# A change to a kernel

A Trainium2 kernel in raw Bass for eight cores. Each change is traced through the code before it is run; then its result is given, and at the end why.

## The inputs

From the reference program:

~~~python
D_MODEL = 1024
BATCH = 16
SEQ = 2048
DEPTH = 2
N_META = 16
POOL_WINDOWS = (2, 4, 8, 16)
POOL_GROUP = 128
POOL_WIDTH = POOL_GROUP * len(POOL_WINDOWS)
N_HEADS = 16
QK_NOPE = 64
QK_ROPE = 32
V_DIM = 64
Q_RANK = 256
KV_RANK = 128
QK_DIM = QK_NOPE + QK_ROPE
ATT_WIDTH = N_HEADS * V_DIM
SM_SCALE = QK_DIM ** -0.5
ROPE_THETA = 10000.0
Q_BLOCK = 128
D_FF = -(-8 * D_MODEL // (3 * 256)) * 256
NORM_EPS = 1e-6
MASK_VALUE = -1e30
IN_SIZES = (POOL_WIDTH, Q_RANK, KV_RANK, QK_ROPE, D_MODEL, D_MODEL)
D_IN = POOL_WIDTH + Q_RANK + KV_RANK + QK_ROPE + 2 * D_MODEL
IN_OFFSETS = (POOL_WIDTH,
              POOL_WIDTH + Q_RANK,
              POOL_WIDTH + Q_RANK + KV_RANK,
              POOL_WIDTH + Q_RANK + KV_RANK + QK_ROPE,
              POOL_WIDTH + Q_RANK + KV_RANK + QK_ROPE + D_MODEL)
kernel_name = "hybrid_pool_mla_gated_block"
def setup_inputs(seed: int = 0) -> dict:
    key = jax.random.key(seed)
    ks = jax.random.split(key, 20)
    def w(k, shape, fan_in):
        return jax.random.normal(k, shape, jnp.float32) * (fan_in ** -0.5)
    def gain(k, shape):
        return 1.0 + 0.05 * jax.random.normal(k, shape, jnp.float32)
    return {
        "x": jax.random.normal(ks[0], (BATCH, SEQ, D_MODEL), jnp.float32),
        "meta_tokens": jax.random.normal(ks[1], (N_META, D_MODEL), jnp.float32),
        "norm_mix_g": gain(ks[2], (DEPTH, D_MODEL)),
        "w_in": w(ks[3], (DEPTH, D_MODEL, D_IN), D_MODEL),
        "pool_w": w(ks[4], (DEPTH, len(POOL_WINDOWS), POOL_GROUP, POOL_GROUP), POOL_GROUP),
        "pool_scale": gain(ks[5], (DEPTH, POOL_WIDTH)),
        "q_norm_g": gain(ks[6], (DEPTH, Q_RANK)),
        "kv_norm_g": gain(ks[7], (DEPTH, KV_RANK)),
        "w_uq": w(ks[8], (DEPTH, Q_RANK, N_HEADS * QK_DIM), Q_RANK),
        "w_ukv": w(ks[9], (DEPTH, KV_RANK, N_HEADS * (QK_NOPE + V_DIM)), KV_RANK),
        "w_pa": w(ks[10], (DEPTH, POOL_WIDTH, D_MODEL), POOL_WIDTH),
        "w_pb": w(ks[11], (DEPTH, ATT_WIDTH, D_MODEL), ATT_WIDTH),
        "w_o": w(ks[12], (DEPTH, D_MODEL, D_MODEL), D_MODEL),
        "norm_ffn_g": gain(ks[13], (DEPTH, D_MODEL)),
        "w_gate": w(ks[14], (DEPTH, D_MODEL, D_FF), D_MODEL),
        "w_up": w(ks[15], (DEPTH, D_MODEL, D_FF), D_MODEL),
        "w_down": w(ks[16], (DEPTH, D_FF, D_MODEL), D_FF),
        "final_norm_g": gain(ks[17], (D_MODEL,)),
    }
~~~

## The kernel

This version passes the check below. Parts that the changes do not touch are left out, as marked.

~~~python
import collections
import numpy as np
from contextlib import ExitStack
import concourse.bass as bass
import concourse.mybir as mybir
from concourse.bass_utils import run_bass_kernel_spmd
F32 = mybir.dt.float32
BF16 = mybir.dt.bfloat16
AF = mybir.ActivationFunctionType
ALU = mybir.AluOpType
D = 1024
KC = 8
NM = 16
SEQ = 2048
L = NM + SEQ
LP = 17 * 128
NS = 2
NCORES = 8
DEPTH = 2
# ... lines 20 to 25 left out
NT_LAYER = 34
TW = 4096
KT = [(128 * i, 128) for i in range(17)]
T512 = [(0, 512), (512, 512), (1024, 512), (1536, 512), (2048, 16)]
QB = [(0, 512), (512, 512), (1024, 512), (1536, 512), (2048, 16)]
VW = 66
BLK = 344
NB = 6
# ... lines 34 to 37 left out
SM_GMIX, SM_GFFN, SM_PSC, SM_QG, SM_KVG, SM_GFIN, SM_N = 0, 8, 16, 20, 22, 23, 31
# ... lines 39 to 41 left out
def blocks_of(t0, n):
    return range(t0 // BLK, (min(t0 + n, L) - 1) // BLK + 1)
PASSES = [(0, (0, 1)), (0, (2, 3, 4)), (1, tuple(range(5))), (2, tuple(range(5))), (3, tuple(range(5)))]
VISITS = [(p, n, hd, qbs) for p, (n, qbs) in enumerate(PASSES) for hd in range(NH)]
def attention_tiles():
    tiles, spans = [], []
    for v, (p, n, hd, qbs) in enumerate(VISITS):
        begin = len(tiles)
        for qb in qbs:
            q0, qn = QB[qb]
            if qn == 16:
                tiles.append((v, qb, None, True, True))
            else:
                nk = (q0 + qn) // 128
                tiles += [(v, qb, ki, ki == 0, ki == nk - 1) for ki in range(nk)]
        spans.append((begin, len(tiles)))
    return tiles, spans
TILES, TILE_SPAN = attention_tiles()
def key_parts(v):
    return (0, 1) if VISITS[v][3] == (0, 1) else (0, 1, 2, 3, 4)
# ... lines 62 to 67 left out
class Plan:
# ... lines 69 to 91 left out
    def count(self):
        self.nth, self.nth_of = {}, {}
        kinds, of = collections.Counter(), collections.Counter()
        for st in self.steps:
            kinds[st[0]] += 1
            of[st[:2]] += 1
            assert st not in self.nth, st
            self.nth[st] = kinds[st[0]]
            self.nth_of[st] = of[st[:2]]
    @staticmethod
    def weight_order():
        order = [(0, TW, ("z", 1, 0, NB - 1, 3)), (3, TW, ("u", 0, 3, 1))]
        for k, (s, l, sp) in enumerate(SPANS):
            base = l * NT_LAYER
            order += [(base + 4 + j, 3072, ("pb", k, j, 1)) for j in range(KC)]
            order += [(base + 12 + i, TW, ("wo", k, 1, 4 * i + 3)) for i in range(2)]
            order += [(base + 14 + i, TW, ("fu", k, 2 * i + 1, 1)) for i in range(FC // 2)]
            order += [(base + 25 + m, FC * 128, ("dn", k, m, 1)) for m in range(KC)]
            if k + 1 < len(SPANS):
                order.append((SPANS[k + 1][1] * NT_LAYER + 3, TW, ("u", k + 1, 3, 1)))
            if l + 1 < DEPTH:
                order.append((base + NT_LAYER, TW, ("z", s, l + 1, 2 * sp + 1, 3)))
        return order
    def place_weights(self):
        ends = [LAT_ENDS, -1, -1]
        self.buffer, self.before, self.turn_of = [0], [None], [1]
# ... lines 118 to 135 left out
    def take(self, idx, name, most=3):
        t = self.taken
        assert self.weights[t][0] == idx, (t, self.weights[t], idx)
        self.taken += 1
        self.ask(t + most)
        assert self.asked > t
        self.tile_of[name] = t
    def emit(self, step):
        assert step not in self.emitted, step
# ... lines 145 to 163 left out
        for cost, st in steps:
# ... lines 165 to 168 left out
        t, cost, st = self.lanes[lane].popleft()
# ... lines 170 to 214 left out
                hold = 0.0
                x = fill[j]
                j += 1
                done_f += x[0]
            x[1]()
            c = x[2] if len(x) > 2 else x[0]
            if c:
                self.passed(c)
    def projections(self, v):
        p, n, hd, qbs = VISITS[v]
# ... lines 225 to 237 stand in the diff
            if i == 1 and len(value_parts(v)) == 1:
                out.append(v_unit(0))
            if i >= 2 and len(value_parts(v)) == 3:
                out.append(v_unit(i - 2))
        return out
    def attention(self, v0, v1, ahead, drain):
        def score(t):
            b = (0, 1, 2, 7)[self.sring % (4 if self.deep else 3)]
            self.sring += 1
            self.in_bank(b, ("score", t))
            self.emit(("score", t))
        def values(t):
            v, qb, ki, first, final = TILES[t]
            hd = VISITS[v][2]
# ... lines 252 to 256 left out
            if final:
                self.emit(("finish", v, qb))
                if hd % 2 == 1:
# ... lines 260 to 269 left out
        def step(t):
            later(t - LAG + 1)
            if t < TILE_SPAN[v1 - 1][1]:
                score(t)
# ... lines 274 to 280 left out
        def tile_cost(t):
            v, qb, ki, first, final = TILES[t]
            return 17 * 27.0 if ki is None else mm_ns(1, 512 - max(0, ki * 128 - QB[qb][0]))
        def value_cost(t):
            v, qb, ki, first, final = TILES[t]
            return 17 * 29.0 if ki is None else 29.0 * (4 - max(0, ki - QB[qb][0] // 128))
        units = []
        for v in range(v0, v1):
            begin, end = TILE_SPAN[v]
# ... lines 290 to 295 left out
            assert not nxt
# ... lines 297 to 311 left out
    def latents(self, s, l, i, split):
# ... lines 313 to 321 left out
        def q_norm():
            if split:
                self.emit(("zsq", s, l, i, 2))
            self.group("qn", s, l, i)
            soon("q", [(590.0, ("cq", s, l, i, j)) for j in range(2)])
        def k_norm():
            self.group("kn", s, l, i)
            soon("k", [(590.0, ("ck", s, l, i)), (2100.0, ("rope", s, l, i))])
# ... lines 330 to 346 left out
    def first_alone(self, count):
        do = self.emit
# ... lines 349 to 369 left out
        do(("wa", 0, 0))
        do(("wa", 1, 1))
# ... lines 372 to 512 left out
    def turn_units(self, k):
        s, l, sp = SPANS[k]
        last = l == DEPTH - 1
        do = self.emit
# ... lines 517 to 535 left out
        u0, t0 = self.latents(s, l + 1, 2 * sp, False)
        u1, t1 = self.latents(s, l + 1, 2 * sp + 1, False)
        return (u[:1] + tile + u[1:3] + nrm[:1] + u[3:4] + nrm[1:] + u[4:] + ready(0) + u0 + t0 + ready(1) + u1 + t1
# ... lines 539 to 566 left out
    def query_blocks(i):
        return [qb for qb, (q0, qn) in enumerate(QB) if q0 < (i + 1) * BLK and q0 + qn > i * BLK]
# ... lines 569 to 617 left out
    def normed(self, e, b):
        return self.nth[("nrm", b, e, KC - 1)]
class Engine:
    def __init__(self, eng):
        self.do = eng
        self.seen = {}
    def wait_ge(self, sem, value):
        if self.seen.get(sem.name, 0) < value:
            self.seen[sem.name] = value
            self.do.wait_ge(sem, value)
def masked(qb, ki):
    return ki is None or ki * 128 >= QB[qb][0]
def build_program():
    nc = bass.Bass("TRN2", target_bir_lowering=False)
    dram = lambda n, s, d, k: nc.dram_tensor(n, s, d, kind=k).ap()
    xT = dram("xT", [NS, D, SEQ], F32, "ExternalInput")
    metaT = dram("metaT", [128, KC * NM], F32, "ExternalInput")
    wst = dram("wst", [DEPTH * NT_LAYER, 128, TW], F32, "ExternalInput")
    smalls_d = dram("smalls", [128, DEPTH * SM_N], F32, "ExternalInput")
    poolw_d = dram("poolw", [DEPTH, 4, 128, 128], F32, "ExternalInput")
    rope_d = dram("rope", [128, L], F32, "ExternalInput")
# ... lines 639 to 641 left out
    hS = dram("hS", [NS, NB, 128, KC * BLK], F32, "Internal")
    nS = dram("nS", [NS * DEPTH, NB, 128, KC * BLK], BF16, "Internal")
    bS = dram("bS", [NS * DEPTH, 128, KC, L], BF16, "Internal")
    fS = dram("fS", [DEPTH, KC, 128, 512], BF16, "Internal")
    P = Plan()
    use, nth, nth_of = P.use, P.nth, P.nth_of
    mask_nth = {}
    for st in P.steps:
        if st[0] == "score" and masked(*TILES[st[1]][1:3]):
            mask_nth[st[1]] = len(mask_nth) + 1
    ffn_order = [st[1:] for st in P.steps if st[0] == "ff"]
# ... lines 653 to 659 stand in the diff
        sems = lambda n, k: [sem("%s%d" % (n, i)) for i in range(k)]
        rope = sbt("rope", [128, L], F32)
        ones = sbt("ones", [128, 128], BF16)
        ident = sbt("ident", [128, 128], BF16)
        meta = sbt("meta", [128, KC * NM], F32)
        meta3 = meta[:, :].rearrange("p (c t) -> p c t", c=KC)
        smalls = sbt("smalls", [128, DEPTH * SM_N], F32)
        invc = sbt("invc", [128, 64], F32)
        WB = [sbt("wb%d" % i, [128, TW], BF16) for i in range(3)]
        WA = [sbt("wa%d" % i, [128, 1536], BF16) for i in range(2)]
        cqn_t = [sbt("cqn%d" % s, [128, 2 * L], BF16) for s in range(NS)]
# ... lines 671 to 677 stand in the diff
        PT = [sbt("pt%d" % i, [128, 512], BF16) for i in range(NPT)]
        rc = [sbt("rc%d" % i, [128, 4], F32) for i in range(2)]
        bp_t = sbt("bp", [128, 17 * 128], BF16)
        bp = bp_t[:, :].rearrange("p (k d) -> p k d", k=17)
        bst = [sbt("bst%d" % i, [128, 512], BF16) for i in range(2)]
        h_t = sbt("h", [128, 2 * KC * BLK], F32)
        h = h_t[:, :].rearrange("p (b c t) -> p b c t", b=2, c=KC)
        hn_t = sbt("hn", [128, 2 * KC * BLK], BF16)
        hn = hn_t[:, :].rearrange("p (b c t) -> p b c t", b=2, c=KC)
        bx_t = sbt("bx", [128, 2 * KC * BLK], BF16)
        bx = bx_t[:, :].rearrange("p (b c t) -> p b c t", b=2, c=KC)
        reg = sbt("act", [128, FC * SPAN], BF16)
# ... lines 690 to 696 left out
        U = reg[:, 32 * BLK:32 * BLK + 4 * UW].rearrange("p (g t) -> p g t", g=4)
        halo = sbt("halo", [128, 64], BF16)
        halo3 = halo[:, :].rearrange("p (g t) -> p g t", g=4)
        wsl = sbt("wsl", [128, 4], F32)
        nx_t = sbt("nx", [128, 2 * KC * BLK], BF16)
        nx = nx_t[:, :].rearrange("p (b c t) -> p b c t", b=2, c=KC)
        rstd = [sbt("rstd%d" % i, [128, BLK], F32) for i in range(2)]
        eab = [sbt("eab%d" % i, [128, 2 * BLK], F32) for i in range(2)]
        sg = [sbt("sg%d" % i, [128, BLK], F32) for i in range(2)]
        zb_t = sbt("zb", [128, 4 * BLK], F32)
        zb = zb_t[:, :].rearrange("p (c t) -> p c t", c=4)
# ... lines 708 to 715 stand in the diff
        h_in, hn_in, bx_in, x_in = sems("h_in", 2), sems("hn_in", 2), sems("bx_in", 2), sems("x_in", 4)
        meta_in, smalls_in, rope_in = sem("meta_in"), sem("smalls_in"), sem("rope_in")
        invc_in, ident_in, poolw_in = sem("invc_in"), sem("ident_in"), sems("poolw_in", DEPTH)
        wpa_in, fold_scaled, fold_stored = sems("wpa_in", DEPTH), sem("fold_scaled"), sems("fold_stored", DEPTH)
        n_stored, h_stored, b_stored = sems("n_stored", 2), sems("h_stored", 2), sems("b_stored", 2)
        init_done, meta_done, kr_done, rc_done = sem("init_done"), sem("meta_done"), sem("kr_done"), sem("rc_done")
        nrm_done, cq_done, ck_done = sem("nrm_done"), sem("cq_done"), sem("ck_done")
        rt_done, rope_done = sem("rt_done"), sem("rope_done")
        halo_done, scan_done, fix_done, pool_done = sem("halo_done"), sem("scan_done"), sem("fix_done"), sem("pool_done")
        merged_done = sem("merged_done")
# ... lines 726 to 729 left out
        def full(name):
            b, u = use[name]
            return ps_full[b], u
        def out(name):
            b, u = use[name]
            return ps_out[b], u
# ... lines 736 to 748 left out
        def q_done(s, l, t0, w):
            return cq_done, nth[("cq", s, l, blocks_of(t0, w)[-1], 1)]
        def kv_done(s, l, t0, w):
            return ck_done, nth[("ck", s, l, blocks_of(t0, w)[-1])]
# ... lines 753 to 758 left out
        def _(eng):
            pe = Engine(eng)
            def chain(o, pairs):
                for i, (a, c) in enumerate(pairs):
                    ins = pe.do.matmul(o, a, c, start=i == 0, stop=i == len(pairs) - 1)
                return ins
            for st in P.steps:
                kind = st[0]
                if st in use:
                    bank, turn = use[st]
                    ps = PS[bank]
                    pe.wait_ge(ps_out[bank], turn - 1)
                if kind in "qkv":
                    _, v, i = st
# ... lines 773 to 816 stand in the diff
                    t = st[1]
                    v, qb, ki, first, final = TILES[t]
                    f = v % 2
                    q0, qn = QB[qb]
                    bank, turn = use[("pv", v, qb)]
                    pt = PT[t % NPT]
                    if first:
                        pe.wait_ge(ps_out[bank], turn - 1)
                    if masked(qb, ki):
                        pe.wait_ge(mask_done, mask_nth[t])
                    else:
                        pe.wait_ge(*out(("score", t)))
                    if ki is None:
                        pe.wait_ge(*out(("v", v, 2)))
                        for i in range(17):
                            kn = KT[i][1]
                            ins = pe.do.matmul(PS[bank][0:16, 0:65], pt[0:kn, i * 16:(i + 1) * 16], Vh[f][0:kn, i, 0:65],
                                               start=i == 0, stop=i == 16)
                    else:
                        if ki % 8 == 0:
                            pe.wait_ge(*out(("v", v, ki // 8)))
                        s0 = max(0, ki - q0 // 128)
                        for u in range(s0, 4):
                            ins = pe.do.matmul(PS[bank][:, u * 65:(u + 1) * 65], pt[:, (u - s0) * 128:(u - s0 + 1) * 128],
                                               Vh[f][:, ki, 0:65], start=first and u == s0, stop=final and u == 3)
                    if final:
                        ins.then_inc(ps_full[bank], 1)
                elif kind == "turn":
# ... lines 845 to 847 left out
                    if qb == 4:
                        ins = pe.do.matmul(ps[:, 0:16], bp[0:16, 16, :], ident[0:16, 0:16], start=True, stop=True)
                    else:
                        for u in range(4):
                            ins = pe.do.matmul(ps[:, u * 128:(u + 1) * 128], bp[:, qb * 4 + u, :], ident[:, :],
                                               start=True, stop=True)
                    ins.then_inc(ps_full[bank], 1)
                elif kind == "sum":
                    _, e, b = st
                    pe.wait_ge(init_done, 1)
                    pe.wait_ge(sq_done, nth[("sq", b, e, KC - 1)])
                    chain(ps[:, :BLK], [(ones[:, :], nx[:, b, m, :]) for m in range(KC)]).then_inc(ps_full[bank], 1)
                elif kind == "z":
# ... lines 861 to 865 left out
                    chain(ps[:, :BLK], [(wv[:, c, j * 128:(j + 1) * 128], nx[:, i % 2, c, :])
                                        for c in range(KC)]).then_inc(ps_full[bank], 1)
                elif kind == "qn":
                    _, s, l, i = st
                    if ("zsq", s, l, i, 1) in nth:
                        pe.wait_ge(zsq_done, nth[("zsq", s, l, i, 1)])
# ... lines 872 to 874 left out
                    chain(ps[:, :BLK], [(ones[:, :], sqq[0][:, :]), (ones[:, :], sqq[1][:, :])]).then_inc(ps_full[bank], 1)
                elif kind == "kn":
                    _, s, l, i = st
                    if ("zsq", s, l, i, 2) in nth:
                        pe.wait_ge(zsq_done, nth[("zsq", s, l, i, 2)])
                    else:
                        pe.wait_ge(*out(("z", s, l, i, 2)))
                    chain(ps[:, :BLK], [(ones[:, :], sqq[2][:, :])]).then_inc(ps_full[bank], 1)
                elif kind == "u":
# ... lines 884 to 888 left out
                    chain(ps[:, :BLK], [(wv[:, c, g * 128:(g + 1) * 128], hn[:, b, c, :])
                                        for c in range(KC)]).then_inc(ps_full[bank], 1)
                elif kind == "fold":
# ... lines 892 to 894 left out
                    chain(ps[:, :], [(poolw[:, l, g, :], wpa[l][:, g, half * 512:(half + 1) * 512])]).then_inc(ps_full[bank], 1)
                elif kind in ("ga", "gb", "pa", "pb"):
# ... lines 897 to 899 left out
                    if kind in ("ga", "gb"):
                        wv = wt[:, 0:2048].rearrange("p (w k c) -> p w k c", w=2, k=8)[:, 0 if kind == "ga" else 1]
                        pe.wait_ge(hn_in[b], 16 * nth_of[("ld_n", b, k)])
                        ins = chain(ps[:, :BLK], [(wv[:, c, :], hn[:, b, c, :]) for c in range(8)])
                    elif kind == "pa":
                        wv = wt[:, 3072:3584].rearrange("p (k c) -> p k c", k=4)
                        pe.wait_ge(pool_done, nth[("pool", k, 3)])
                        ins = chain(ps[:, :BLK], [(wv[:, c, :], yT[:, c, b * BLK:(b + 1) * BLK]) for c in range(4)])
                    else:
                        wv = wt[:, 2048:3072].rearrange("p (k c) -> p k c", k=8)
                        pe.wait_ge(bx_in[b], 16 * nth_of[("ld_b", b, k)])
                        ins = chain(ps[:, :BLK], [(wv[:, c, :], bx[:, b, c, :]) for c in range(8)])
                    ins.then_inc(ps_full[bank], 1)
                elif kind == "wo":
# ... lines 914 to 917 left out
                    pe.wait_ge(merged_done, nth[("pb", k, KC - 1, b)])
                    chain(ps[:, :BLK], [(wv[:, c, m % 4 * 128:(m % 4 + 1) * 128], merged[:, c, b * BLK:(b + 1) * BLK])
                                        for c in range(KC)]).then_inc(ps_full[bank], 1)
                elif kind in ("fg", "fu"):
# ... lines 922 to 926 left out
                    chain(ps[:, :BLK], [(wv[:, i, :], hn[:, b, i, :]) for i in range(KC)]).then_inc(ps_full[bank], 1)
                elif kind == "dn":
# ... lines 929 to 933 left out
                    chain(ps[:, :BLK], [(wv[:, c, :], actT[:, c, b * BLK:(b + 1) * BLK])
                                        for c in range(FC)]).then_inc(ps_full[bank], 1)
        @block.scalar
        def _(eng):
            act = Engine(eng)
            stored = [0, 0]
            def fn(o, i, f, **kw):
                return act.do.activation(out=o, in_=i, func=f, **kw)
            for st in P.steps:
# ... lines 943 to 945 left out
                    ps = PS[bank]
                if kind == "st_n":
                    stored[st[1]] += 1
                elif kind == "score":
                    t = st[1]
                    v, qb, ki, first, final = TILES[t]
                    cols = 272 if ki is None else QB[qb][1] - max(0, ki * 128 - QB[qb][0])
                    act.wait_ge(*full(st))
                    fn(PT[t % NPT][:, :cols], ps[:, :cols], AF.Exp, scale=SM_SCALE).then_inc(ps_out[bank], 1)
                elif kind == "k" and on_act(st):
# ... lines 956 to 962 stand in the diff
                    act.wait_ge(*full(st))
                    fn(Vh[v % 2][:, 8 * i:8 * i + cnt, 0:64], ps[:, :cnt * 64].rearrange("p (k d) -> p k d", k=cnt),
                       AF.Copy).then_inc(ps_out[bank], 1)
                elif kind == "turn" and on_act(st):
                    _, r, v, qb = st
                    qn = QB[qb][1]
                    act.wait_ge(b_stored[r], 16 * (nth_of[st] - 1))
                    act.wait_ge(*full(st))
                    fn(bst[r][:, :qn], ps[:, :qn], AF.Copy).then_inc(ps_out[bank], 1)
                elif kind == "sq":
# ... lines 973 to 977 left out
                    else:
# ... lines 979 to 984 left out
                            act.wait_ge(h_in[b], 16 * nth_of[("ld_m", b, s, i)])
                        if i >= 2:
                            act.wait_ge(*full(("z", s, 0, i - 2, 3)))
                        elif s == 1:
                            act.wait_ge(*full(("z", 0, 0, NB - 2 + i, 3)))
                    act.wait_ge(n_stored[b], 16 * stored[b])
                    fn(nx[:, b, m, :], h[:, b, m, :], AF.Square).then_inc(sq_done, 1)
                elif kind in ("sum", "qn", "kn"):
                    if kind == "sum":
                        r, n, done = rstd[st[2]], D, rstd_done
# ... lines 995 to 1000 stand in the diff
                elif kind == "z":
                    _, s, l, i, j = st
                    if j < 3 and ("zsq", s, l, i, 0) not in nth:
                        act.wait_ge(*((cq_done, nth[("cq", s, l, i, 0)] - 1) if j < 2 else (ck_done, nth[("ck", s, l, i)] - 1)))
                        act.wait_ge(*full(st))
                        fn(zb[:, j, :], ps[:, :BLK], AF.Copy)
                        fn(sqq[j][:, :], ps[:, :BLK], AF.Square).then_inc(ps_out[bank], 1)
                elif kind == "zsq":
                    _, s, l, i, j = st
                    act.wait_ge(*out(("z", s, l, i, j)))
                    fn(sqq[j][:, :], zb[:, j, :], AF.Square).then_inc(zsq_done, 1)
                elif kind == "u":
                    _, k, g, b = st
                    if k:
                        act.wait_ge(pool_done, nth[("pool", k - 1, g)])
                    act.wait_ge(*full(st))
                    lo = 16 + b * BLK
                    fn(U[:, g, lo:lo + BLK], ps[:, :BLK], AF.Copy).then_inc(ps_out[bank], 1)
                elif kind in ("ga", "gb"):
                    _, k, j, b = st
                    s, l, sp = SPANS[k]
                    if j:
                        act.wait_ge(merged_done, nth[("pb", k, j - 1, b)])
                    else:
                        if k:
                            act.wait_ge(merged_done, nth[("pb", k - 1, KC - 1, b)])
                        if b == 0 and wsum_of(k) == 1:
                            act.wait_ge(pool_done, nth[("pool", k, 3)])
                    act.wait_ge(*full(st))
                    o = 0 if kind == "ga" else BLK
                    fn(eab[b][:, o:o + BLK], ps[:, :BLK], AF.Tanh, scale=0.5).then_inc(ps_out[bank], 1)
                elif kind == "ft":
                    _, k, c, b = st
                    z = nth[("ff", k, c, b)] - 1
                    if z >= 2:
                        act.wait_ge(*out(("fu",) + ffn_order[z - 2]))
                    act.wait_ge(*full(("fg", k, c, b)))
                    fn(sg[z % 2][:, :], PS[use[("fg", k, c, b)][0]][:, :BLK], AF.Tanh, scale=0.5).then_inc(ft_done, 1)
        @block.vector
        def _(eng):
            dve = Engine(eng)
            def tt(o, a, c, op):
                return dve.do.tensor_tensor(out=o, in0=a, in1=c, op=op)
            def stt(o, a, s, c, op0, op1):
                return dve.do.scalar_tensor_tensor(out=o, in0=a, scalar=s, in1=c, op0=op0, op1=op1)
# ... lines 1046 to 1054 stand in the diff
                kind = st[0]
                if st in use:
                    bank, turn = use[st]
                    ps = PS[bank]
                if kind == "ld_x":
                    c = st[1]
                    dve.wait_ge(meta_in, 16)
                    copy(h[:, 0, c:c + 2, 0:NM], meta3[:, c:c + 2, :]).then_inc(meta_done, 1)
                elif kind == "meta":
                    _, b, k = st
                    if k == "lat":
                        dve.wait_ge(nrm_done, P.normed(("mix", 0, NB - 2), 0))
                    else:
                        dve.wait_ge(*h_loaded(k, 0))
                    copy(h[:, 0, :, 0:NM], meta3).then_inc(meta_done, 1)
                elif kind == "kr":
                    v = st[1]
                    p, n, hd, qbs = VISITS[v]
# ... lines 1073 to 1081 stand in the diff
                    dve.wait_ge(rope_in, 16)
                    dve.wait_ge(*full(st))
                    copy(QhT[v % 2][0:64, t0:t0 + w], ps[0:64, :w])
                    tt(QhT[v % 2][64:128, t0:t0 + w], ps[64:128, :w], rope[64:128, t0:t0 + w],
                       ALU.mult).then_inc(ps_out[bank], 1)
                elif kind == "k" and not on_act(st):
# ... lines 1088 to 1094 stand in the diff
                    dve.wait_ge(*full(st))
                    copy(Vh[v % 2][:, 8 * i:8 * i + cnt, 0:64],
                         ps[:, :cnt * 64].rearrange("p (k d) -> p k d", k=cnt)).then_inc(ps_out[bank], 1)
                elif kind == "turn" and not on_act(st):
                    _, r, v, qb = st
                    qn = QB[qb][1]
                    dve.wait_ge(b_stored[r], 16 * (nth_of[st] - 1))
                    dve.wait_ge(*full(st))
                    copy(bst[r][:, :qn], ps[:, :qn]).then_inc(ps_out[bank], 1)
                elif kind == "finish":
                    _, v, qb = st
# ... lines 1106 to 1108 left out
                    dve.wait_ge(*full(("pv", v, qb)))
                    if qb == 4:
                        dve.do.reciprocal(out=rc[r][0:16, 0:1], in_=PS[bank][0:16, 64:65]).then_inc(rc_done, 1)
                        dve.wait_ge(rc_done, nth[st])
                        ins = dve.do.tensor_scalar(out=bp[0:16, 16, o:o + 64], in0=PS[bank][0:16, 0:64],
                                                   scalar1=rc[r][0:16, 0:1], scalar2=None, op0=ALU.mult)
                    else:
                        v = PS[bank][:, 0:260].rearrange("p (u d) -> p u d", u=4)
                        dve.do.reciprocal(out=rc[r][:, :], in_=v[:, :, 64]).then_inc(rc_done, 1)
                        dve.wait_ge(rc_done, nth[st])
                        ins = tt(bp[:, qb * 4:qb * 4 + 4, o:o + 64], v[:, :, 0:64],
                                 rc[r][:, :].unsqueeze(2).broadcast_to([128, 4, 64]), ALU.mult)
                    ins.then_inc(ps_out[bank], 1)
                elif kind == "nrm":
                    _, b, e, c = st
                    if e[0] == "mix":
                        dst, g = nx, sm(0, SM_GMIX + c)
                    elif e[0] == "ffn":
                        dst, g = hn, sm(SPANS[e[1]][1], SM_GFFN + c)
                    else:
                        l = SPANS[e[1]][1]
                        dst, g = (h, sm(l, SM_GFIN + c)) if l == DEPTH - 1 else (nx, sm(l + 1, SM_GMIX + c))
                    dve.wait_ge(smalls_in, 16)
                    dve.wait_ge(rstd_done, nth[("sum", e, b)])
                    stt(dst[:, b, c, :], h[:, b, c, :], g, rstd[b][:, :], ALU.mult, ALU.mult).then_inc(nrm_done, 1)
# ... lines 1134 to 1139 stand in the diff
                        dve.wait_ge(*full(st))
                        copy(zb[:, j, :], ps[:, :BLK]).then_inc(ps_out[bank], 1)
                elif kind == "cq":
                    _, s, l, i, j = st
                    dve.wait_ge(rq_done, nth[("qn", s, l, i)])
                    stt(cqn[s][:, j, i * BLK:(i + 1) * BLK], zb[:, j, :], sm(l, SM_QG + j), rq[:, :],
                        ALU.mult, ALU.mult).then_inc(cq_done, 1)
                elif kind == "ck":
                    _, s, l, i = st
                    dve.wait_ge(rk_done, nth[("kn", s, l, i)])
                    stt(ckvn[s][:, i * BLK:(i + 1) * BLK], zb[:, 2, :], sm(l, SM_KVG), rk[:, :],
                        ALU.mult, ALU.mult).then_inc(ck_done, 1)
                elif kind == "rope":
                    _, s, l, i = st
# ... lines 1154 to 1159 stand in the diff
                    tt(kr[64 * s:64 * s + 32, t0:t0 + BLK], rt[0], rt[1], ALU.add)
                    tt(kr[64 * s + 32:64 * s + 64, t0:t0 + BLK], rt[0], rt[1], ALU.add).then_inc(rope_done, 1)
                elif kind == "halo":
                    k = st[1]
                    if k:
                        dve.wait_ge(*full(("dn", k - 1, KC - 1, 1)))
                    if SPANS[k][2] == 0:
                        for g in range(4):
                            dve.do.memset(U[:, g, 0:16], 0.0)
                        dve.do.memset(wsl[:, :], 0.0).then_inc(halo_done, 1)
                    else:
                        for g in range(4):
                            ins = copy(U[:, g, 0:16], halo3[:, g, :])
                        ins.then_inc(halo_done, 1)
                elif kind == "scan":
# ... lines 1175 to 1177 left out
                    dve.wait_ge(pool_done, nth[("pool", k, g)] - 1)
# ... lines 1179 to 1182 left out
                elif kind == "pool":
                    _, k, g = st
                    ws, wnd = wsum[wsum_of(k)], POOL_W[g]
                    dve.wait_ge(scan_done, nth[("scan", k, g)])
                    copy(wsl[:, g:g + 1], ws[:, SPAN - 1:SPAN])
# ... lines 1188 to 1191 left out
                    copy(halo3[:, g, :], U[:, g, UW - 16:UW])
                    stt(yT[:, g, :], ws, 1.0 / wnd, U[:, g, 16:UW], ALU.mult, ALU.subtract).then_inc(pool_done, 1)
                elif kind == "fold_w":
# ... lines 1195 to 1197 left out
                    for g in range(4):
                        ins = dve.do.tensor_scalar(out=poolw[:, l, g, :], in0=poolw[:, l, g, :], scalar1=sm(l, SM_PSC + g),
                                                   scalar2=None, op0=ALU.mult)
                    ins.then_inc(fold_scaled, 1)
                elif kind == "fold":
                    _, l, g, half = st
                    dve.wait_ge(*full(st))
                    copy(folded[l][:, 4 * half:4 * half + 4, g, :],
                         ps[:, :].rearrange("p (j n) -> p j n", j=4)).then_inc(ps_out[bank], 1)
                elif kind == "pa":
                    _, k, j, b = st
                    dve.wait_ge(*out(("ga", k, j, b)))
                    dve.wait_ge(*full(st))
                    stt(eab[b][:, 0:BLK], eab[b][:, 0:BLK], 1.0, ps[:, :BLK], ALU.add, ALU.mult).then_inc(ps_out[bank], 1)
                elif kind == "pb":
                    _, k, j, b = st
                    dve.wait_ge(*out(("gb", k, j, b)))
                    dve.wait_ge(*full(st))
                    stt(eab[b][:, BLK:], eab[b][:, BLK:], 1.0, ps[:, :BLK], ALU.add, ALU.mult).then_inc(ps_out[bank], 1)
# ... lines 1217 to 1221 left out
                elif kind == "wo":
                    _, k, b, m = st
                    dve.wait_ge(*h_loaded(k, b))
                    if ("meta", 0, k) in nth:
                        dve.wait_ge(meta_done, 4 + nth[("meta", 0, k)])
                    dve.wait_ge(*full(st))
                    stt(h[:, b, m, :], ps[:, :BLK], 0.5, h[:, b, m, :], ALU.mult, ALU.add).then_inc(ps_out[bank], 1)
                elif kind == "fp":
                    _, k, c, b = st
                    z = nth[("ff", k, c, b)] - 1
                    bank, turn = use[("fg", k, c, b)]
                    dve.wait_ge(ft_done, nth[("ft", k, c, b)])
                    stt(sg[z % 2][:, :], sg[z % 2][:, :], 1.0, PS[bank][:, :BLK], ALU.add, ALU.mult).then_inc(ps_out[bank], 1)
                elif kind == "ff":
                    _, k, c, b = st
                    z = nth[st] - 1
                    bank, turn = use[("fu", k, c, b)]
                    dve.wait_ge(*full(("fu", k, c, b)))
                    dve.wait_ge(*out(("fg", k, c, b)))
                    tt(actT[:, c, b * BLK:(b + 1) * BLK], sg[z % 2][:, :], PS[bank][:, :BLK],
                       ALU.mult).then_inc(ps_out[bank], 1)
                elif kind == "dn":
                    _, k, m, b = st
                    dve.wait_ge(*full(st))
                    stt(h[:, b, m, :], ps[:, :BLK], 0.5, h[:, b, m, :], ALU.mult, ALU.add).then_inc(ps_out[bank], 1)
        @block.gpsimd
        def _(eng):
            pool = Engine(eng)
            for st in P.steps:
# ... lines 1251 to 1253 left out
                elif kind == "w":
                    _, i, t = st
                    idx, w, _ = P.weights[t]
                    if P.before[t] is not None:
                        pool.wait_ge(*full(P.weights[P.before[t]][2]))
                    pool.do.dma_start(out=WB[i][:, :w], in_=wst[idx, :, :w]).then_inc(w_in[i], 16)
# ... lines 1260 to 1263 left out
                elif kind == "wa":
                    _, i, g = st
                    p, n, hd, qbs = VISITS[4 * g]
# ... lines 1267 to 1269 left out
                    elif g >= 2:
                        pool.wait_ge(*full(final_projection(4 * (g - 2) + 3)))
                    t = g % 4
                    pool.do.dma_start(out=WA[i][:, :], in_=wst[l * NT_LAYER + 1 + t // 2, :, t % 2 * 1536:(t % 2 + 1) * 1536]
# ... lines 1274 to 1276 left out
                elif kind == "fold_ld":
                    for l in range(DEPTH):
                        pool.do.dma_start(out=poolw[:, l], in_=poolw_d[l].rearrange("g d c -> d g c")).then_inc(poolw_in[l], 16)
                    for l in range(DEPTH):
                        pool.do.dma_start(out=(hn_t, bx_t)[l][:, 0:TW], in_=wst[l * NT_LAYER + 33]).then_inc(wpa_in[l], 16)
                elif kind == "score":
                    t = st[1]
                    v, qb, ki, first, final = TILES[t]
                    if masked(qb, ki):
                        m0, mw = (256, 16) if ki is None else (0, 128)
                        ap = PT[t % NPT][:, m0:m0 + mw]
                        pool.wait_ge(*out(st))
                        pool.do.affine_select(out=ap, in_=ap, pattern=[[1, mw]], compare_op=ALU.is_ge, fill=0.0, base=0,
                                              channel_multiplier=-1).then_inc(mask_done, 1)
        @block.sync
        def _(eng):
            sp_ = Engine(eng)
            def load_x(b, s, i):
                lo, hi = block_cols(i)
                xs = xT[s].rearrange("(c p) t -> p c t", p=128)
                return sp_.do.dma_start(out=h[:, b, :, lo - i * BLK:], in_=xs[:, :, lo - NM:hi - NM])
            sp_.do.dma_start(out=meta[:, :], in_=metaT).then_inc(meta_in, 16)
            for st in P.steps:
                kind = st[0]
                if kind == "consts":
                    if st[1] == 0:
                        sp_.do.dma_start(out=smalls[:, :], in_=smalls_d).then_inc(smalls_in, 16)
                    elif st[1] == 1:
                        sp_.do.dma_start(out=rope[:, :], in_=rope_d).then_inc(rope_in, 16)
# ... lines 1306 to 1328 left out
                elif kind == "ld_n":
# ... lines 1330 to 1332 left out
                    if k:
                        sp_.wait_ge(*full(("fu", k - 1, FC - 1, b)))
                    else:
                        sp_.wait_ge(*full(("fold", 0, 3, 1)))
                    sp_.do.dma_start(out=hn_t[:, b * KC * BLK:(b + 1) * KC * BLK], in_=nS[l * NS + s, 2 * sp + b]).then_inc(hn_in[b], 16)
                elif kind == "ld_b":
# ... lines 1339 to 1344 left out
                    if k:
                        sp_.wait_ge(*full(("pb", k - 1, KC - 1, b)))
                    else:
                        sp_.wait_ge(*full(("fold", 1, 3, 1)))
# ... lines 1349 to 1358 left out
                elif kind == "st_o":
# ... lines 1360 to 1362 left out
                    lo, hi = block_cols(i)
                    os_ = outT[s].rearrange("(c p) t -> p c t", p=128)
                    sp_.wait_ge(nrm_done, P.normed(("out", k, b), b))
                    sp_.do.dma_start(out=os_[:, :, lo - NM:hi - NM], in_=h[:, b, :, lo - i * BLK:]).then_inc(h_stored[b], 16)
# ... lines 1367 to 1371 left out
                elif kind == "turn":
                    _, r, v, qb = st
                    n, c = VISITS[v][1], VISITS[v][2] // 2
                    q0, qn = QB[qb]
                    sp_.wait_ge(*out(st))
                    sp_.do.dma_start(out=bS[n, :, c, q0:q0 + qn], in_=bst[r][:, :qn]).then_inc(b_stored[r], 16)
# ... lines 1378 to 1380 left out
def _ktile(W, cols):
    K = W.shape[0]
    kc = K // 128
    return W[:, cols].reshape(kc, 128, len(cols)).transpose(1, 0, 2).reshape(128, kc * len(cols))
def _pack_weights(w_in, w_uq, w_ukv, w_pa, w_pb, w_o, w_gate, w_up, w_down):
    wst = np.zeros((DEPTH * NT_LAYER, 128, TW), np.float32)
    ar = np.arange
    for l in range(DEPTH):
        base = l * NT_LAYER
        kr = 896 + ar(32)
        kr_sw = 896 + (ar(32) + 16) % 32
        lat_cols = np.concatenate([512 + ar(256), 768 + ar(128), kr, kr_sw])
        wlat = np.zeros((D, 512), np.float32)
        wlat[:, :448] = w_in[l][:, lat_cols]
        wst[base + 0, :, :] = _ktile(wlat, ar(512))
        for t in range(2):
# ... lines 1397 to 1406 stand in the diff
            wst[base + 4 + j, :, 0:1024] = _ktile(w_in[l], 928 + c)
            wst[base + 4 + j, :, 1024:2048] = _ktile(w_in[l], 1952 + c)
            wst[base + 4 + j, :, 2048:3072] = _ktile(w_pb[l], c)
        wst[base + 33, :, :] = _ktile(w_pa[l], ar(1024))
        for half in range(2):
            wst[base + 12 + half] = _ktile(w_o[l], half * 512 + ar(512))
        for i in range(FC // 2):
            for cc in range(2):
                c = (2 * i + cc) * 128 + ar(128)
                wst[base + 14 + i, :, (2 * cc) * 1024:(2 * cc + 1) * 1024] = _ktile(w_gate[l], c)
                wst[base + 14 + i, :, (2 * cc + 1) * 1024:(2 * cc + 2) * 1024] = _ktile(w_up[l], c)
        for m in range(8):
            wst[base + 25 + m, :, :FC * 128] = _ktile(w_down[l], m * 128 + ar(128))
    return wst
def _consts():
    inv = (1.0 / (np.float32(10000.0) ** (np.arange(0, 32, 2, dtype=np.float32) / np.float32(32)))).astype(np.float32)
    ang = (np.arange(L, dtype=np.float32)[:, None] * inv[None, :]).astype(np.float32)
# ... lines 1424 to 1427 left out
    rope = np.concatenate([cos2, sin2, cos2, sin2], 0).astype(np.float32)
# ... lines 1429 to 1431 left out
    return rope, invc
_CACHE = {}
def kernel(x, meta_tokens, norm_mix_g, w_in, pool_w, pool_scale, q_norm_g, kv_norm_g, w_uq, w_ukv,
# ... lines 1435 to 1440 left out
    wst = _pack_weights(f(w_in), f(w_uq), f(w_ukv), f(w_pa), f(w_pb), f(w_o), f(w_gate), f(w_up), f(w_down))
# ... lines 1442 to 1451 left out
    rope, invc = _consts()
# ... lines 1453 to 1455 left out
    for c in range(NCORES):
        xs = np.ascontiguousarray(x[NS * c:NS * (c + 1)].transpose(0, 2, 1))
        in_maps.append({"xT": xs, "metaT": metaT, "wst": wst, "smalls": smalls, "poolw": poolw,
                        "rope": rope, "invc": invc, "ident": np.eye(128, dtype=np.float32)})
# ... lines 1460 to 1464 left out
~~~

## The check

Each version is built for the chip and then run in the instruction-level simulator with its race detector on. The run must end, and the outputs must be finite and agree with the reference within bounds. A version can fail by a data race, a semaphore race, a deadlock, NaN or inf, wrong values, a read of memory that it has not written, or a refusal by the build. The simulator fills memory that was never written with NaN and refuses most reads of bytes that still belong to an earlier tile.

## Change 1, to the kernel above

~~~diff
--- before.py
+++ after.py
@@ -225,13 +225,13 @@
         def begin():
             if v % 4 == 0 and v and v // 4 + 1 < len(VISITS) // 4:
                 self.emit(("wa", (v // 4 + 1) % 2, v // 4 + 1))
-            if hd < 2:
+            if hd < 3:
                 self.emit(("kr", v))
         def v_unit(vg):
             return (8 * 29.0 if vg < 2 else 29.0, lambda: self.group("v", v, vg))
         out = [(0.0, begin)]
         for i, (t0, w) in enumerate(T512):
-            if i in key_parts(v):
+            if v % 2 == 0 and i in key_parts(v):
                 out.append((mm_ns(1, w), lambda i=i: self.group("k", v, i)))
             if i in qbs:
                 out.append((mm_ns(2, w), lambda i=i: self.group("q", v, i)))
@@ -653,7 +653,8 @@
     order = {st: i for i, st in enumerate(P.steps)}
     for v in range(2, len(VISITS)):
         assert order[("values", TILE_SPAN[v - 2][1] - 1)] < order[("v", v, 0)]
-        assert order[("score", TILE_SPAN[v - 2][1] - 1)] < order[("k", v, 0)]
+        if v % 2 == 0:
+            assert order[("score", TILE_SPAN[v - 2][1] - 1)] < order[("k", v, 0)]
     with ExitStack() as st_:
         sbt = lambda n, s, d: st_.enter_context(nc.sbuf_tensor("sb_" + n, s, d))
         sem = lambda n: st_.enter_context(nc.semaphore(n))
@@ -671,7 +672,7 @@
         cqn = [t[:, :].rearrange("p (c t) -> p c t", c=2) for t in cqn_t]
         ckvn = [sbt("ckvn%d" % s, [128, LP], BF16) for s in range(NS)]
         kr = sbt("kr", [128, L], BF16)
-        KhT = [sbt("kh%d" % i, [128, LP], BF16) for i in range(2)]
+        KhT = [sbt("kh%d" % i, [128, LP], BF16) for i in range(3)]
         QhT = [sbt("qh%d" % i, [128, L], BF16) for i in range(2)]
         Vh_t = [sbt("vh%d" % i, [128, 17 * VW], BF16) for i in range(2)]
         Vh = [t[:, :].rearrange("p (k d) -> p k d", k=17) for t in Vh_t]
@@ -708,8 +709,7 @@
         wsum = [zb_t[:, 0:SPAN], eab[0][:, :]]
         sqq = [sbt("sqq%d" % i, [128, BLK], BF16) for i in range(3)]
         rq, rk = sg
-        rt_t = sbt("rt", [32, 2 * BLK], F32)
-        rt = [rt_t[:, i * BLK:(i + 1) * BLK] for i in range(2)]
+        rt = [zb[0:32, 3, :], rq[0:32, :]]
         PS = [st_.enter_context(nc.psum_tensor("ps%d" % i, [128, 512], F32)) for i in range(8)]
         ps_full, ps_out = sems("ps_full", 8), sems("ps_out", 8)
         w_in, wa_in = sems("w_in", 3), sems("wa_in", 2)
@@ -773,44 +773,44 @@
                     p, n, hd, qbs = VISITS[v]
                     s, l = attn(n)
                     g = v // 4
-                    wa, off = WA[g % 2], hd % 4 * 384
+                    wa, pair, odd = WA[g % 2], hd % 4 // 2 * 768, hd % 2
                     pe.wait_ge(wa_in[g % 2], 16 * (g // 2 + 1))
                 if kind == "q":
                     t0, w = T512[i]
                     pe.wait_ge(*q_done(s, l, t0, w))
-                    chain(ps[:, :w], [(wa[:, off + c * 128:off + (c + 1) * 128], cqn[s][:, c, t0:t0 + w])
+                    chain(ps[:, :w], [(wa[:, pair + odd * 256 + c * 128:pair + odd * 256 + (c + 1) * 128], cqn[s][:, c, t0:t0 + w])
                                       for c in range(2)]).then_inc(ps_full[bank], 1)
                 elif kind == "k":
                     t0, w = T512[i]
                     pe.wait_ge(*kv_done(s, l, t0, w))
-                    chain(ps[:, :w], [(wa[:, off + 256:off + 384], ckvn[s][:, t0:t0 + w])]).then_inc(ps_full[bank], 1)
+                    chain(ps[:, :w], [(wa[:, pair + 512:pair + 640], ckvn[s][:, t0:t0 + w])]).then_inc(ps_full[bank], 1)
                 elif kind == "v":
                     kts = KT[8 * i:8 * i + 8]
                     pe.wait_ge(init_done, 1)
                     pe.wait_ge(*kv_done(s, l, kts[0][0], len(kts) * 128))
                     for j, (k0, kn) in enumerate(kts):
-                        ins = pe.do.matmul(ps[:kn, j * 64:(j + 1) * 64], ckvn[s][:, k0:k0 + kn], wa[:, off + 320:off + 384],
+                        ins = pe.do.matmul(ps[:kn, j * 64:(j + 1) * 64], ckvn[s][:, k0:k0 + kn], wa[:, pair + 640 + odd * 64:pair + 704 + odd * 64],
                                            start=True, stop=True)
                     ins.then_inc(ps_full[bank], 1)
                 elif kind == "score":
                     v, qb, ki, first, final = TILES[st[1]]
-                    f = v % 2
+                    f, f3 = v % 2, v % 3
                     q0, qn = QB[qb]
                     if ("kr", v) in nth:
                         pe.wait_ge(kr_done, nth[("kr", v)])
                     if first:
                         pe.wait_ge(*out(("q", v, qb)))
                     if ki is None:
-                        pe.wait_ge(*out(("k", v, 4)))
+                        pe.wait_ge(*out(("k", v - v % 2, 4)))
                         for i in range(17):
-                            ins = pe.do.matmul(ps[:, i * 16:(i + 1) * 16], KhT[f][:, i * 128:(i + 1) * 128],
+                            ins = pe.do.matmul(ps[:, i * 16:(i + 1) * 16], KhT[f3][:, i * 128:(i + 1) * 128],
                                                QhT[f][:, q0:q0 + 16], start=True, stop=True)
                     else:
                         if ki % 4 == 0:
-                            pe.wait_ge(*out(("k", v, ki // 4)))
+                            pe.wait_ge(*out(("k", v - v % 2, ki // 4)))
                         k0 = ki * 128
                         c0 = max(0, k0 - q0)
-                        ins = pe.do.matmul(ps[:, :qn - c0], KhT[f][:, k0:k0 + 128], QhT[f][:, q0 + c0:q0 + qn],
+                        ins = pe.do.matmul(ps[:, :qn - c0], KhT[f3][:, k0:k0 + 128], QhT[f][:, q0 + c0:q0 + qn],
                                            start=True, stop=True)
                     ins.then_inc(ps_full[bank], 1)
                 elif kind == "values":
@@ -956,7 +956,8 @@
                     _, v, i = st
                     t0, w = T512[i]
                     act.wait_ge(*full(st))
-                    fn(KhT[v % 2][0:64, t0:t0 + w], ps[0:64, :w], AF.Copy).then_inc(ps_out[bank], 1)
+                    fn(KhT[v % 3][0:64, t0:t0 + w], ps[0:64, :w], AF.Copy)
+                    fn(KhT[(v + 1) % 3][0:64, t0:t0 + w], ps[64:128, :w], AF.Copy).then_inc(ps_out[bank], 1)
                 elif kind == "v" and on_act(st):
                     _, v, i = st
                     cnt = len(KT[8 * i:8 * i + 8])
@@ -995,6 +996,8 @@
                     else:
                         r, n, done = (rq, 256, rq_done) if kind == "qn" else (rk, 128, rk_done)
                     act.wait_ge(*full(st))
+                    if kind == "qn":
+                        act.wait_ge(rope_done, nth[("rope",) + st[1:]] - 1)
                     fn(r[:, :], ps[:, :BLK], AF.Ln, scale=1.0 / n, bias=EPS).then_inc(ps_out[bank], 1)
                     act.wait_ge(*out(st))
                     fn(r[:, :], r[:, :], AF.Exp, scale=-0.5).then_inc(done, 1)
@@ -1046,9 +1049,10 @@
             def copy(o, a):
                 return dve.do.tensor_copy(out=o, in_=a)
             dve.do.memset(ones[:, :], 1.0)
+            for i in range(3):
+                dve.do.memset(KhT[i][:, L:LP], 0.0)
             for i in range(2):
                 dve.do.memset(Vh[i][:, :, 64:VW], 1.0)
-                dve.do.memset(KhT[i][:, L:LP], 0.0)
                 ins = dve.do.memset(ckvn[i][:, L:LP], 0.0)
             ins.then_inc(init_done, 1)
             for st in P.steps:
@@ -1073,9 +1077,9 @@
                     s, l = attn(n)
                     lo, hi = (0, 3 * BLK) if p == 0 else (3 * BLK, L) if p == 1 else (0, L)
                     if p > 1:
-                        dve.wait_ge(*full(("score", TILE_SPAN[v - 2][1] - 1)))
+                        dve.wait_ge(*full(("score", TILE_SPAN[v - 3][1] - 1)))
                     dve.wait_ge(rope_done, nth[("rope", s, l, (hi - 1) // BLK)])
-                    copy(KhT[v % 2][64:128, lo:hi], kr[64 * s:64 * s + 64, lo:hi]).then_inc(kr_done, 1)
+                    copy(KhT[v % 3][64:128, lo:hi], kr[64 * s:64 * s + 64, lo:hi]).then_inc(kr_done, 1)
                 elif kind == "q":
                     _, v, i = st
                     t0, w = T512[i]
@@ -1088,7 +1092,8 @@
                     _, v, i = st
                     t0, w = T512[i]
                     dve.wait_ge(*full(st))
-                    copy(KhT[v % 2][0:64, t0:t0 + w], ps[0:64, :w]).then_inc(ps_out[bank], 1)
+                    copy(KhT[v % 3][0:64, t0:t0 + w], ps[0:64, :w])
+                    copy(KhT[(v + 1) % 3][0:64, t0:t0 + w], ps[64:128, :w]).then_inc(ps_out[bank], 1)
                 elif kind == "v" and not on_act(st):
                     _, v, i = st
                     cnt = len(KT[8 * i:8 * i + 8])
@@ -1134,6 +1139,7 @@
                 elif kind == "z":
                     _, s, l, i, j = st
                     if j == 3:
+                        dve.wait_ge(rope_done, nth[("rope", s, l, i)] - 1)
                         dve.wait_ge(*full(st))
                         copy(zb[0:64, 3, :], ps[0:64, :BLK]).then_inc(ps_out[bank], 1)
                     elif ("zsq", s, l, i, 0) in nth:
@@ -1154,6 +1160,7 @@
                     t0 = i * BLK
                     dve.wait_ge(rope_in, 16)
                     dve.wait_ge(*out(("z", s, l, i, 3)))
+                    dve.wait_ge(cq_done, nth[("cq", s, l, i, 1)])
                     tt(rt[0], zb[0:32, 3, :], rope[0:32, t0:t0 + BLK], ALU.mult)
                     tt(rt[1], zb[32:64, 3, :], rope[32:64, t0:t0 + BLK], ALU.mult).then_inc(rt_done, 1)
                     dve.wait_ge(rt_done, nth[st])
@@ -1397,10 +1404,10 @@
             for hh in range(8):
                 h = t * 8 + hh
                 qc = np.concatenate([h * 96 + ar(64), h * 96 + 64 + ar(32), h * 96 + 64 + (ar(32) + 16) % 32])
-                o = hh * 384
-                wst[base + 1 + t, :, o:o + 256] = _ktile(w_uq[l], qc)
-                wst[base + 1 + t, :, o + 256:o + 320] = w_ukv[l][:, h * 128 + ar(64)]
-                wst[base + 1 + t, :, o + 320:o + 384] = w_ukv[l][:, h * 128 + 64 + ar(64)]
+                o, odd = hh // 2 * 768, hh % 2
+                wst[base + 1 + t, :, o + odd * 256:o + odd * 256 + 256] = _ktile(w_uq[l], qc)
+                wst[base + 1 + t, :, o + 512 + odd * 64:o + 576 + odd * 64] = w_ukv[l][:, h * 128 + ar(64)]
+                wst[base + 1 + t, :, o + 640 + odd * 64:o + 704 + odd * 64] = w_ukv[l][:, h * 128 + 64 + ar(64)]
         wst[base + 3, :, :] = _ktile(w_in[l], ar(512))
         for j in range(8):
             c = j * 128 + ar(128)
~~~

### Trace

1. Hunks in order.
 - `begin`: `kr` is emitted for `hd < 3`.
 - `projections`: `k` groups only for even `v`.
 - Build assertion on `k`: even `v` only.
 - `KhT`: three buffers, +4352 B.
 - `rt`: tensor removed (2752 B); now views of `zb` chunk 3 and `rq` (`sg[0]`).
 - PE: `q`, `k`, `v` weight slices by pair; scores read `KhT[v % 3]` and wait on `("k", v - v % 2, …)`.
 - ACT and DVE `k`: two copies from one bank, one increment.
 - ACT `qn`: new wait on `rope_done`.
 - DVE init: three memsets.
 - DVE `kr`: waits on `v - 3`, writes `v % 3`.
 - DVE `z` j=3 waits on `rope_done`; `rope` waits on `cq_done`.
 - Host packing: 768 columns per pair.

2. Weight layout. The host writes `o = hh // 2 * 768`: queries at 0 and 256, keys at 512 and 576, values at 640 and 704. A WA load takes 1536 columns, so four heads. Visit 0: `pair = 0`, `odd = 0`, q 0:256, k 512:640, v 640:704. Visit 3: `hd % 4 // 2 * 768 = 768`, odd 1, q 1024:1280, v 1472:1536. Visit 15: same offsets in the last group. All match the host and end within 1536. The `k` product has the even head on partitions 0:64 and the odd head on 64:128, as the two copies read them.

3. Do three key buffers suffice? The `k` steps for even v write `v % 3` and `(v + 1) % 3`, the latter last used by v-2 and the former by v-3. At v=2 the targets are 2 and 0; visit 1 still reads 1. At v=16 they are 1 and 2; visit 15 reads 0. At v=78 they are 0 and 1; visit 77 reads 2. The assertion `order[("score", TILE_SPAN[v - 2][1] - 1)] < order[("k", v, 0)]` still holds for even v. Matmuls complete in program order (the Trainium skill's TensorE page), so `wait_ge(*full(st))` on the key product implies that those scores have finished. No overwrite of live keys.

4. Does an odd score get its keys? Visit 17, ki=0 waits on `out(("k", 16, 0))`, a step that exists because 16 is even and in the same pass (16 visits per pass). ki=4 waits on part 1. Visit 79 waits on ("k", 78, …). The 16-query tile waits on part 4; parts 0 to 3 were waited for by the same visit's qb 3, since ki reaches 15. The increment sits on the second copy; ScalarE and VectorE are strict FIFO queues, and the completion update belongs to the later instruction, the same form as `q`'s copy followed by `tt`. Issue order alone would not prove completion, but the second copy starts after the first on that pipeline; the VectorE page says a next op does not start until the pipe empties. For ACT the skill states FIFO only; the unchanged `z` evacuation has the pattern `fn(zb…)`, `fn(sqq…).then_inc`, with `cq` later reading `zb`. This is a small residue.

5. Are the copies legal? The input is PSUM partitions 64:128 in fp32, the output SBUF 0:64 in bf16; both starts are quadrant boundaries and there is one tensor input. ScalarE and VectorE may both read PSUM. The `kr` copy already moves between halves on VectorE. Both copies of one step run on one engine, so the bank has one reader.

6. Rotary rows. Pass 0 visits 0, 1, 2 fill buffers 0, 1, 2 with columns 0:1032. Pass 1 visits 16, 17, 18 fill buffers 1, 2, 0 with 1032:2064, without a score wait; pass 0 scores read only columns below 1024, so bytes are disjoint. Rows below 1032 remain from pass 0 and belong to the same sample. Pass 2 visits 32, 33, 34 write buffers 2, 0, 1; the last readers are visits 29, 30, 31, exactly `v - 3`. Visit 34 thus waits on visit 31's last score. Visits from hd 3 reuse buffers whose `kr_done` PE has already met. The three memsets of L:LP precede `init_done`, which PE waits for at `v`.

7. Is `rt` safe in its new home? `rt[0]` multiplies `zb[0:32, 3]` in place, same elements, and `rt[1]` reads `zb[32:64]` and `rope[32:64]`, both in quadrant 1, writing `rq[0:32]`. The adds have both inputs at partition 0. `rt_done` still separates products from sums. `zb` chunk 3 lies at columns 1032:1376; `wsum` covers columns 0:688 of `zb_t`, so no overlap.

8. Who else uses `rq`? `cq` reads it, and `rope` waits on `cq_done` for j=1, so both readers are over. The next `qn` waits for `nth[rope] - 1`, all earlier ropes, before Ln. First block: value 0, no wait. Second block: 1. Last (24th): 23. FFN `ft` writes `sg[0]`, which waits on `full(("fg", …))`; gate products need `hn` normalised by DVE, work of a later span. The exact PE wait line there is left out.

9. Can the new waits lock? `z` j=3 waits on the preceding rope on its own queue. The unchanged code already needed that order: z's copy would otherwise overwrite chunk 3 before the earlier rope read it. So the rope precedes. `rope` needs `cq` j=1 of its block to precede it in the list. `q_norm` passes `cq` to `soon("q", …)` with 590 ns each, `k_norm` passes `ck` (590) and then `rope` to `soon("k", …)`. The lane-picking lines and the explicit order in `first_alone` are left out. A lock would need rope overtaking the second `cq`; nothing printed shows it. Likewise `qn` locks only if `cq` of block i precedes rope i-1.

10. Space. Printed tensors after the change: rope 8256; ones, ident, meta, smalls, invc 1528; WB 24576; WA 6144; cqn 16512; ckvn 8704; kr 4128; KhT 13056; QhT 8256; Vh 4488; rc 32; bp 4352; bst 2048; h 22016; hn and bx 22016; act 30272; halo and wsl 144; nx 11008; rstd 2752; eab 5504; sg 2752; zb 5504; sqq 2064. The sum is 206112 B against about 212992, leaving 6880 for PT at 1024 each. `NPT` is left out, as are lines 690 to 696; six fit. Growth is 1600 B net, and the total cannot be closed.

11. `final_projection` is left out. An odd visit's printed list ends with a `v` unit in every pass, i=1 or i=4, so the natural last step still exists.

12. Weighing. No printed line gives a fault. The residual risks are the hidden lane order for `rope` behind `cq` (a hang) and the unseen space total (a refusal). The riskiest new access is the write of `KhT[(v + 1) % 3]` while v-1 is scored; the assertion on v-2's last score together with `full(st)` closes it. The forecast is a pass.

Verdict before the run: it passes the check (chance of passing: 80 in 100).

### Result

The version passed the check. It also gave the right result on a Trainium2 chip.

## Why change 1 passed

A near version failed with a data race:

~~~text
RaceCondition: Single-core race (core 0)
WRITE(sb_zb) without proper synchronization with prior op READ(sb_zb) which is DVE instruction #36, but this WRITE is only synchronized with DVE instructions through #34.
Prior Instruction I-56506 : DVE TensorTensor out=[dt.bfloat16@sb_kr_set+66048:[[2064, 32], [1, 344]]] in=[dt.float32@sb_zb_set+1032:[[1376, 32], [1, 344]], dt.float32@sb_sg0_set:[[344, 32], [1, 344]]] op=AluOpType.add  update:S[rope_done]++1
Current Instruction I-56508 : DVE TensorCopy out=[dt.float32@sb_zb_set+1032:[[1376, 64], [1, 344]]] in=[dt.float32@ps5_set:[[512, 64], [1, 344]]]  update:S[ps_out5]++1
~~~

From that version to this one:

~~~diff
--- before.py
+++ after.py
@@ -1140,4 +1140,5 @@
                     _, s, l, i, j = st
                     if j == 3:
+                        dve.wait_ge(rope_done, nth[("rope", s, l, i)] - 1)
                         dve.wait_ge(*full(st))
                         copy(zb[0:64, 3, :], ps[0:64, :BLK]).then_inc(ps_out[bank], 1)
~~~

The place most likely to break is the new home of `rt[0]`, `zb[0:32, 3, :]`. The two `rope` adds now read chunk 3 of `zb`, and the next block's `copy(zb[0:64, 3, :], ps[0:64, :BLK])` rewrites it on the same engine. The line `dve.wait_ge(rope_done, nth[("rope", s, l, i)] - 1)` keeps it right: `rope_done` is incremented by the second add. The second block's copy waits for 1, the last of 24 for 23.

The near version lacks only that line. Its message names the pair: the add with input `sb_zb_set+1032` that updates `rope_done`, and the copy writing `sb_zb_set+1032`. Output offset 66048 is 32 × 2064, row 32 of `kr`, column 0, so this is the second add of a sample-0 first block. The add is DVE #36, while the copy is ordered only through #34, likely the second product, which `dve.wait_ge(rt_done, nth[st])` covers.

In the kernel before the change `rt` was its own tensor, so `zb` chunk 3 was read only by the products, and the `rt_done` wait protected them. The deciding rule comes from the message: queue order on DVE does not count as completion. Whether the near version's overlap corrupts data on a chip was not run.

The trace in hindsight. The forecast was right, but on incomplete grounds. Step 9 met the deciding wait and asked only whether it locks. Step 7 closed the new `rt` with "`rt_done` still separates products from sums" and did not ask about the next `z` copy against the adds; step 12 named `KhT` as the riskiest access.

Step 4 is false where it leans on "a next op does not start until the pipe empties": the VectorE page calls that gap no data-visibility fence and says an op that is not held starts earlier. The "only if" that ends step 9 is too narrow: `qn` would also lock if the earlier `rope` stood behind any DVE step that waits on ScalarE work placed after that `qn`.

The 206112 B, the buffer indices and the semaphore values recount correctly.

Steps 9, 10 and 11 rested on left-out lines: lane order, `NPT`, `final_projection` and `value_parts`. The pass settles the lock, space and natural-last-step doubts.

To carry over. When scratch is moved into a buffer that another step rewrites, list the scratch's last readers and check that a wait or an explicit drain orders the next writer after them, even if both run on the same engine.
